# A change to a kernel

A Trainium2 kernel in Tile for eight cores. Each change is traced through the code before it is run; then its result is given, and at the end why.

## The inputs

From the reference program:

~~~python
D_MODEL = 2048
BATCH = 1
SEQ = 512
DEPTH = 2
NORM_EPS = 1e-6
BLOCK = 128
LRU_WIDTH = 1024
LRU_BLOCKS = 8
LRU_BLOCK_DIM = LRU_WIDTH // LRU_BLOCKS
CONV_WIDTH = 4
LRU_C = 8.0
SWA_Q_HEADS = 16
SWA_KV_HEADS = 2
SWA_HEAD_DIM = 64
SWA_GROUP = SWA_Q_HEADS // SWA_KV_HEADS
SWA_WIDTH = SWA_Q_HEADS * SWA_HEAD_DIM
SWA_KV_WIDTH = SWA_KV_HEADS * SWA_HEAD_DIM
WINDOW = 128
EVEN_SPLITS = [LRU_WIDTH, LRU_WIDTH, SWA_WIDTH, SWA_KV_WIDTH, SWA_KV_WIDTH, SWA_WIDTH]
EVEN_IN = sum(EVEN_SPLITS)
EVEN_MIX = LRU_WIDTH + SWA_WIDTH
MLA_HEADS = 8
MLA_Q_RANK = 768
MLA_KV_RANK = 512
MLA_NOPE = 128
MLA_ROPE = 64
MLA_V = 128
MLA_WIDTH = MLA_HEADS * MLA_V
ROPE_THETA = 10000.0
DIFF_HEADS = 8
DIFF_QK = 64
DIFF_V = 2 * DIFF_QK
DIFF_QK_WIDTH = DIFF_HEADS * 2 * DIFF_QK
DIFF_WIDTH = DIFF_HEADS * DIFF_V
DIFF_LAYER_IDX = 1
DIFF_LAMBDA_INIT = 0.8 - 0.6 * math.exp(-0.3 * DIFF_LAYER_IDX)
ODD_IN = sum(ODD_SPLITS)
ODD_MIX = MLA_WIDTH + DIFF_WIDTH
~~~

The reference program's inputs, by name, type and shape, before any split over the cores:

~~~text
x: bfloat16 [1, 512, 2048]
norm_gains: bfloat16 [2, 2048]
final_norm_gain: bfloat16 [2048]
l0_w_in: bfloat16 [2048, 4352]
l0_conv_w: bfloat16 [4, 1024]
l0_conv_b: bfloat16 [1024]
l0_gate_x_w: bfloat16 [8, 128, 128]
l0_gate_x_b: bfloat16 [8, 128]
l0_gate_a_w: bfloat16 [8, 128, 128]
l0_gate_a_b: bfloat16 [8, 128]
l0_lru_lambda: bfloat16 [1024]
l0_sinks: bfloat16 [16]
l0_w_out: bfloat16 [2048, 2048]
l1_w_in: bfloat16 [2048, 6464]
l1_q_norm: bfloat16 [768]
l1_w_uq: bfloat16 [768, 1536]
l1_kv_norm: bfloat16 [512]
l1_w_ukv: bfloat16 [512, 2048]
l1_lambda_q1: bfloat16 [64]
l1_lambda_k1: bfloat16 [64]
l1_lambda_q2: bfloat16 [64]
l1_lambda_k2: bfloat16 [64]
l1_subln: bfloat16 [128]
l1_w_out: bfloat16 [2048, 2048]
~~~

## The kernel

This version passes the check below. Parts that the changes do not touch are left out, as marked.

~~~python
import math
import ml_dtypes
import numpy as np
import concourse.bass as bass
from concourse import mybir
from concourse.replica_groups import get_cc_xor_peer_info
AL = mybir.AluOpType
AF = mybir.ActivationFunctionType
AX = mybir.AxisListType
BF = mybir.dt.bfloat16
F16 = mybir.dt.float16
F32 = mybir.dt.float32
I32 = mybir.dt.int32
ALLC = ("core_a", "core_b", "hbm")
LAMBDA_INIT = 0.8 - 0.6 * math.exp(-0.3)
NEG = -1e9
def input_shard_spec():
    return {
        "final_norm_gain": (ALLC,),
        "l0_conv_w": (None, ALLC),
        "l0_conv_b": (ALLC,),
        "l0_gate_x_w": (ALLC, None, None),
# ... lines 23 to 34 left out
def _consts():
# ... lines 36 to 45 left out
    csq = np.concatenate([cos, cos, -sin, sin], 0).astype(np.float32)
    tk = np.zeros((96, 1024), np.float32)
    sel = np.zeros((96, 258), np.float32)
    for r in range(8):
# ... lines 50 to 61 left out
        sel[12 * r + 10, 257] = sel[12 * r + 11, 257] = 1.0
    return cb, csq, tk, sel.astype(np.float16)
def kernel(tc, ins, outs):
    nc = tc.nc
# ... lines 66 to 74 left out
    with tc.sbuf_pool(name="sb", bufs=1) as sb, tc.psum_pool(name="ps", bufs=1) as ps:
        def TB(shape, dt, name):
            return sb.tile(shape, dt, name=name)
        p0c = tc.sbuf_pool(name="p0", bufs=1)
        p0 = p0c.__enter__()
        def T0(shape, dt, name):
            return p0.tile(shape, dt, name=name)
        def PA(name, dt=F32):
            return ps.tile([128, 512], dt, name=name, tag="A", bufs=4)
        def PS(name, dt=F32):
            return ps.tile([128, 512 if dt == F32 else 1024], dt, name=name, tag="S", bufs=2)
        def PT(name, dt=F32):
            return ps.tile([128, 512 if dt == F32 else 1024], dt, name=name, tag="T", bufs=2)
        x_d = ins["x"][0].rearrange("(t p) d -> p t d", p=128)
        w0 = ins["l0_w_in"][:].rearrange("(k p) c -> p k c", p=128)
        w1 = ins["l1_w_in"][:].rearrange("(k p) c -> p k c", p=128)
        prm = TB([32, 128], BF, "prm")
        nc.vector.memset(prm[:], 0.0)
        lamc = TB([128, 1], BF, "lamc")
        nc.scalar.dma_start(lamc[:], ins["l0_lru_lambda"][:, None])
        cb = TB([128, 384], BF, "cb")
        nc.scalar.dma_start(cb[:], cb_d[:])
        nc.scalar.dma_start(prm[0:16, :], ins["norm_gains"][0].rearrange("(r c) -> r c", c=128))
        identb = cb[:, 0:128]
        xn = T0([128, 4, 2048], BF, "xn")
        wx = T0([128, 16, 128], BF, "wx")
        wq = T0([128, 16, 128], BF, "wq")
        wkv = T0([128, 16, 128], BF, "wkv")
        def ldx(j):
            nc.sync.dma_start(xn[:, :, 256 * j:256 * j + 256], x_d[:, :, 256 * j:256 * j + 256])
        for j in range(4):
            ldx(j)
        nc.sync.dma_start(wx[:, 0:8, :], w0[:, 0:8, bass.ds(pid * 128, 128)])
# ... lines 108 to 112 left out
        nc.sync.dma_start(wq[:], w0[:, :, bass.ds(pid * 128 + 2048, 128)])
        nc.gpsimd.dma_start(prm[16:20, :], ins["l0_conv_w"][:])
        nc.gpsimd.dma_start(prm[20:21, :], ins["l0_conv_b"][None, :])
        nc.gpsimd.dma_start(prm[21:22, :], ins["l0_gate_x_b"][:])
        nc.gpsimd.dma_start(prm[22:23, :], ins["l0_gate_a_b"][:])
        nc.gpsimd.dma_start(prm[24:25, :], ins["l1_subln"][None, :])
        wgx = TB([128, 128], BF, "wgx")
        wga = TB([128, 128], BF, "wga")
        nc.gpsimd.dma_start(wgx[:], ins["l0_gate_x_w"][0])
        nc.gpsimd.dma_start(wga[:], ins["l0_gate_a_w"][0])
        rows = TB([1, 1024], BF, "rows")
        nc.gpsimd.dma_start(rows[0:1, 160:162], ins["l0_sinks"][None, :])
        wlg = T0([128, 16, 128], BF, "wlg")
        nc.sync.dma_start(wlg[:], w0[:, :, bass.ds(pid * 128 + 1024, 128)])
        wsg = T0([128, 16, 128], BF, "wsg")
        nc.sync.dma_start(wsg[:], w0[:, :, bass.ds(pid * 128 + 3328, 128)])
        nc.sync.dma_start(rows[0:1, 0:96], ins["l1_q_norm"][None, :])
        nc.sync.dma_start(rows[0:1, 96:160], ins["l1_kv_norm"][None, :])
        nc.sync.dma_start(rows[0:1, 256:512], ins["final_norm_gain"][None, :])
        for i, n in enumerate(("l1_lambda_q1", "l1_lambda_k1", "l1_lambda_q2", "l1_lambda_k2")):
            nc.sync.dma_start(rows[0:1, 512 + 64 * i:576 + 64 * i], ins[n][None, :])
        xo = T0([128, 4, 256], BF, "xo")
        nc.sync.dma_start(xo[:], x_d[:, :, bass.ds(pid * 256, 256)])
        g1r = TB([2, 128], BF, "g1r")
        nc.sync.dma_start(g1r[:], ins["norm_gains"][1].rearrange("(r c) -> r c", c=128)[bass.ds(pid * 2, 2), :])
        wo0 = T0([128, 16, 256], BF, "wo0")
        nc.sync.dma_start(wo0[:], ins["l0_w_out"][:].rearrange("(k p) c -> p k c", p=128))
        wlat = TB([128, 16, 168], BF, "wlat")
        nc.sync.dma_start(wlat[:, :, 0:96], w1[:, :, bass.ds(pid * 96, 96)])
        nc.sync.dma_start(wlat[:, :, 96:160], w1[:, :, bass.ds(pid * 64 + 768, 64)])
        nc.sync.dma_start(wlat[:, :, 160:168], w1[:, :, bass.ds(pid * 8 + 1280, 8)])
        wl1 = {n: sb.tile([128, 16, 128], BF, name="w_" + n) for n in ("dq", "dk", "dv", "mg", "dg")}
        wl1_off = {"dq": 2368, "dk": 3392, "dv": 4416, "mg": 1344, "dg": 5440}
        wuq = TB([128, 6, 256], BF, "wuq")
        wukv = TB([128, 4, 256], BF, "wukv")
        wo1 = TB([128, 16, 256], BF, "wo1")
        sel = TB([96, 258], F16, "sel")
        def gated(dst, src, after):
            if after is not None:
                idx = tuple([slice(0, 1)] + [0] * (len(dst.shape) - 2) + [slice(0, 1)])
                nc.gpsimd.tensor_copy(dst[idx], after)
            nc.sync.dma_start(dst, src)
        def load_w1(n, after):
            gated(wl1[n][:], w1[:, :, bass.ds(pid * 128 + wl1_off[n], 128)], after)
        load_w1("dq", None)
        load_w1("dk", None)
        ya_all = TB([128, 8, 512], F16, "ya_all")
        yb_all = TB([128, 8, 512], F16, "yb_all")
# ... lines 161 to 164 left out
        gkv = TB([128, 4, 512], F16, "gkv")
        g3 = TB([96, 512], F16, "g3")
        yd_all = ya_all
        rcv = [hxf[t // 2][:, 2064 * (t % 2):2064 * (t % 2) + 2064].bitcast(F32).rearrange("p (r f) -> p r f", r=8) for t in range(4)]
        for h in hxf:
            nc.gpsimd.memset(h[:, 4096:4128], 0.0)
        identh = TB([128, 128], F16, "identh")
        onesf = TB([128, 128], F32, "onesf")
        onesb = TB([128, 128], BF, "onesb")
        p1_box = []
        def newton(v, n, name, scale, eps):
            vv = sb.tile([128, n], F32, name=name + "_v")
            nc.vector.tensor_scalar(vv[:], v, scale, eps, op0=AL.mult, op1=AL.add)
            y = sb.tile([128, n], F32, name=name + "_y")
            nc.vector.tensor_scalar(y[:].bitcast(I32), vv[:].bitcast(I32), -0.5, 1597463007.0, op0=AL.mult, op1=AL.add)
            a = sb.tile([128, n], F32, name=name + "_a")
            for _ in range(2):
                nc.vector.scalar_tensor_tensor(a[:], y[:], -0.5, y[:], op0=AL.mult, op1=AL.mult)
                nc.vector.tensor_tensor(a[:], a[:], vv[:], op=AL.mult)
                nc.vector.scalar_tensor_tensor(y[:], a[:], 1.5, y[:], op0=AL.add, op1=AL.mult)
            return y, vv
        def bcast_cols(col, name):
            hl = sb.tile([128, 2, 4], BF, name=name + "_hl")
            nc.vector.tensor_copy(hl[:, 0, :], col)
            nc.vector.tensor_tensor(hl[:, 1, :], col, hl[:, 0, :], op=AL.subtract)
            p = PT(name + "_p")
            for t in range(4):
                for e in range(2):
                    nc.tensor.matmul(p[:, 128 * t:128 * t + 128], lhsT=hl[:, e, t:t + 1].to_broadcast([128, 128]), rhs=identb, start=(e == 0), stop=(e == 1))
            r = (p1_box[0] if p1_box else sb).tile([128, 512], F32, name=name)
            nc.scalar.copy(r[:], p[:])
            return r
        with tc.manual_schedule(engines={mybir.EngineType.PE}), tc.collective(
            replica_groups=groups,
            shared_outs=[t[:] for t in (ya_all, yb_all, hxf[0], hxf[1], ssq_all, gq, gkv, g3)],
            sems=17,
        ) as cc:
            sems = iter(cc.sems)
            def allgather(dst, src, pattern, **sizes):
                s = next(sems)
                inc = cc.remote_dma_broadcast_einops(dst, src, remote_sem=s, repeat=pattern, sizes=sizes or None)
                cc.wait_inc(s, inc, acquire=[dst])
            queue = []
            def push(cost, fn):
                queue.append((cost, fn))
            def fill(n):
                while queue and (n > 0 or queue[0][0] == 0):
                    c, fn = queue.pop(0)
                    fn()
                    n -= c
            def drain():
                fill(10 ** 6)
            def mm_t(dst, w, kt, rhs, st, sp):
                nc.tensor.matmul(dst[:], lhsT=w[:, kt, :], rhs=rhs, start=st, stop=sp)
            epsc = TB([128, 1], F32, "epsc")
            nc.vector.memset(epsc[:], 1e-6)
            nc.vector.memset(onesf[:], 1.0)
            nc.vector.memset(onesb[:], 1.0)
            nc.vector.tensor_copy(identh[:], identb)
            g0p = PT("g0p", BF)
            nc.tensor.transpose(g0p[:, 0:16], prm[0:16, :], identb[0:16, 0:16])
            g0c = TB([128, 16], F32, "g0c")
            nc.vector.tensor_copy(g0c[:], g0p[:, 0:16])
            hT = T0([128, 16, 512], BF, "hT")
            pzx = PA("pzx")
            ssq0 = TB([128, 4, 3], F32, "ssq0")
            sqj = T0([128, 1024], BF, "sqj")
            sqv = T0([128, 1024], BF, "sqv")
            sp4 = TB([128, 2], F32, "sp4")
            nc.scalar.activation(sp4[:, 0:1], lamc[:], AF.Softplus, scale=-1.0)
            nc.scalar.activation(sqj[:, 0:1], sp4[:, 0:1], AF.Sqrt)
            nc.vector.tensor_scalar(sp4[:, 1:2], sp4[:, 0:1], -4.0, None, op0=AL.mult)
            nc.vector.tensor_scalar(sp4[:, 0:1], sp4[:, 0:1], 4.0, None, op0=AL.mult)
            def xtr(j):
# ... lines 239 to 246 left out
                if j in (3, 5, 7):
                    c0, c1 = {3: (0, 1024), 5: (1024, 1536), 7: (1536, 2048)}[j]
                    for t in range(4):
                        if j != 5 and t == 3:
                            nc.vector.tensor_tensor_reduce(out=sqv[:, 0:c1 - c0], in0=xn[:, t, c0:c1], in1=xn[:, t, c0:c1], scale=1.0, scalar=0.0,
                                                           op0=AL.mult, op1=AL.add, accum_out=ssq0[:, t, j // 2 - 1:j // 2])
                        else:
                            nc.scalar.activation(sqj[:, 0:c1 - c0], xn[:, t, c0:c1], AF.Square, accum_out=ssq0[:, t, j // 2 - 1:j // 2])
            def zx(kt):
                mm_t(pzx, wx, kt, hT[:, kt, :], kt == 0, kt == 15)
            for j in range(4):
                xtr(j)
            kz = T0([128, 2, 512], F16, "kz")
            nc.gpsimd.memset(kz[:], 0.0)
            vz = T0([128, 4, 2, 128], F16, "vz")
            nc.gpsimd.memset(vz[:], 0.0)
            xin = T0([128, 516], F16, "xin")
            nc.gpsimd.memset(xin[:, 0:3], 0.0)
# ... lines 265 to 299 left out
                    def f(t=t, k4=k4):
                        for kt in range(4 * k4, 4 * k4 + 4):
                            nc.tensor.matmul(pzkv[:, 128 * t:128 * t + 128], lhsT=hT[:, kt, 128 * t:128 * t + 128], rhs=wkv[:, kt, :], start=(kt == 0), stop=(kt == 15))
                    push(1, f)
            kk = T0([128, 4, 128], F16, "kk")
            def kv_out():
                zkv = pzkv[:].rearrange("p (t c) -> p t c", t=4)
                r0b = r0[:].unsqueeze(2).to_broadcast([128, 4, 64])
                nc.vector.tensor_tensor(kk[:, :, 0:64], zkv[:, :, 0:64], r0b, op=AL.mult)
                nc.vector.tensor_tensor(vz[:, :, 0, 0:64], zkv[:, :, 64:128], r0b, op=AL.mult)
                nc.gpsimd.tensor_copy(kk[:, :, 64:128], kk[:, :, 0:64])
                nc.gpsimd.tensor_copy(vz[:, :, 1, 64:128], vz[:, :, 0, 0:64])
            push(0, kv_out)
            def k_tr():
                ktp = PT("ktp", F16)
                for t in range(4):
                    nc.tensor.transpose(ktp[:, 128 * t:128 * t + 128], kk[:, t, :], identh[:])
                nc.scalar.copy(kz[0:64, 0, :], ktp[0:64, 0:512])
                nc.vector.tensor_copy(kz[64:128, 1, :], ktp[64:128, 0:512])
# ... lines 319 to 361 left out
            def ya_out():
                nc.vector.tensor_tensor(gl[:], pzl[:], rb0[:], op=AL.mult)
                nc.scalar.activation(tl[:], gl[:], AF.Tanh, scale=0.5)
                nc.vector.scalar_tensor_tensor(gl[:], tl[:], 1.0, gl[:], op0=AL.add, op1=AL.mult)
                nc.vector.scalar_tensor_tensor(ya[:], hh[:], 0.5, gl[:], op0=AL.mult, op1=AL.mult)
                allgather(ya_all[:], ya[:], "R p f -> S p R f")
# ... lines 368 to 371 left out
            def gs_out():
                nc.vector.tensor_tensor(gs[:], pzs[:], rb0[:], op=AL.mult)
                nc.scalar.activation(ts_[:], gs[:], AF.Tanh, scale=0.5)
                nc.vector.scalar_tensor_tensor(gs[:], ts_[:], 1.0, gs[:], op0=AL.add, op1=AL.mult)
# ... lines 376 to 398 left out
            def swa_tr(n):
                tpp = PT("tpp", F16)
                lo = 0 if n else 128
                for h in range(2):
                    for b in range(lo // 128, 2):
                        nc.tensor.transpose(tpp[:, 256 * h + 128 * b:256 * h + 128 * b + 128], pw[:, n, h, 128 * b:128 * b + 128], identh[:])
                if n:
                    nc.scalar.copy(pwT[:, n, :, :].rearrange("p a b -> p (a b)"), tpp[:, 0:512])
                else:
                    for h in range(2):
                        nc.vector.tensor_copy(pwT[:, n, 2 * h + 1, :], tpp[:, 256 * h + 128:256 * h + 256])
            def swa_pv(n):
                todo = [(h, b) for h in range(2) for b in range(0 if n else 1, 2)]
                for i, (h, b) in enumerate(todo):
                    nc.tensor.matmul(po[:, 128 * n:128 * n + 128], lhsT=vz[:, n - 1 + b, h, :], rhs=pwT[:, n, 2 * h + b, :], start=(i == 0), stop=(i == len(todo) - 1))
            px = {}
            def px_res(m):
                px[m] = PA("px%d" % m)
                for t in range(4):
                    nc.tensor.matmul(px[m][:, 128 * t:128 * t + 128], lhsT=xo[:, t, 128 * m:128 * m + 128], rhs=identb, start=(t == 0), stop=False)
            def px_a(m, r):
                nc.tensor.matmul(px[m][:], lhsT=wo0[:, r, 128 * m:128 * m + 128], rhs=ya_all[:, r, :], start=False, stop=False)
# ... lines 421 to 483 left out
            dkz = TB([128, 2, 512], F16, "dkz")
            nc.gpsimd.memset(dkz[:], 0.0)
            p0c.__exit__(None, None, None)
            p1c = tc.sbuf_pool(name="p1", bufs=1, reuse_waits="tile")
            p1 = p1c.__enter__()
            p1_box.append(p1)
            def T1(shape, dt, name):
                return p1.tile(shape, dt, name=name)
            csq = T1([128, 512], F32, "csq")
            tk = T1([96, 1024], F32, "tk")
            plat = [PA("plat0"), PA("plat1")]
            pdq, pdk = PA("pdq"), PA("pdk")
            pdv = {}
            def latd(t):
                return plat[t // 2][:, 168 * (t % 2):168 * (t % 2) + 168]
            def nat(m, r, dst, w, n, per):
                for t in range(4):
                    nc.tensor.matmul(dst(t), lhsT=hx[m][:, r, 128 * t:128 * t + 128], rhs=w[:, 2 * r + m, :n],
                                     start=(m == 0 and r == 0 and t % per == 0), stop=(m == 1 and r == 7 and t % per == per - 1))
            def tra(m, r, dst, w):
                mm_t(dst, w, 2 * r + m, hx[m][:, r, :], m == 0 and r == 0, m == 1 and r == 7)
            def lat_m(m):
                for r in range(8):
                    nat(m, r, latd, wlat, 168, 2)
            def dv_m(m, r):
                if m == 0 and r == 0:
                    pdv["p"] = PA("pdv")
                nat(m, r, lambda t: pdv["p"][:, 128 * t:128 * t + 128], wl1["dv"], 128, 4)
            sc_m = 192.0 ** -0.5
            lat_m(0)
            for r in range(8):
                tra(0, r, pdq, wl1["dq"])
            for r in range(8):
                tra(0, r, pdk, wl1["dk"])
            lat_m(1)
            for r in range(4):
                tra(1, r, pdq, wl1["dq"])
            ps1 = PT("ps1")
            for t in range(4):
                nc.tensor.matmul(ps1[:, t:t + 1], lhsT=ssq_all[:, 128 * t:128 * t + 128], rhs=onesf[0:8, 0:1], start=True, stop=True)
            r1, _ = newton(ps1[:, 0:4], 4, "nr1", 1.0 / 2048, 1e-6)
            r1s = T1([128, 4], F32, "r1s")
            nc.vector.tensor_tensor(r1s[:], r1[:], inv0[:], op=AL.mult)
            for r in range(4, 8):
                tra(1, r, pdq, wl1["dq"])
            for r in range(4):
                tra(1, r, pdk, wl1["dk"])
            rb1 = bcast_cols(r1s[:], "rb1")
            gated(wuq[:, :, 0:192], ins["l1_w_uq"][:].rearrange("(p t) c -> p t c", t=6), r1s[0:1, 1:2])
            gated(wukv[:], ins["l1_w_ukv"][:].rearrange("(p t) c -> p t c", t=4), r1s[0:1, 2:3])
            gated(csq[:], csq_d[:], r1s[0:1, 0:1])
            gated(tk[:], tk_d[:], r1s[0:1, 1:2])
            gated(sel[:], sel_d[:], r1s[0:1, 2:3])
            nc.gpsimd.tensor_copy(wuq[:, :, 192:224], wuq[:, :, 160:192])
            nc.gpsimd.tensor_copy(wuq[:, :, 224:256], wuq[:, :, 128:160])
            lath = T1([128, 4, 172], F16, "lath")
            lss = T1([128, 4, 2], F32, "lss")
# ... lines 541 to 543 left out
            for t in range(4):
                nc.scalar.activation(lsj[:, 0:96], latd(t)[:, 0:96], AF.Square, scale=r1s[:, t:t + 1], accum_out=lss[:, t, 0:1])
                nc.scalar.activation(lsj[:, 0:64], latd(t)[:, 96:160], AF.Square, scale=r1s[:, t:t + 1], accum_out=lss[:, t, 1:2])
            for i in range(2):
                nc.vector.tensor_tensor(lath[:, 2 * i:2 * i + 2, 160:168], plat[i][:, 0:336].rearrange("p (t c) -> p t c", t=2)[:, :, 160:168],
                                        r1s[:, 2 * i:2 * i + 2].unsqueeze(2).to_broadcast([128, 2, 8]), op=AL.mult)
            lh = lath[:, :, 168:172].rearrange("p t (a b) -> p t a b", b=2)
            nc.vector.tensor_copy(lh[:, :, :, 0], lss[:])
            nc.vector.tensor_tensor(lh[:, :, :, 1], lss[:], lh[:, :, :, 0], op=AL.subtract)
            sA, sB = T1([96, 512], F16, "sA"), T1([76, 512], F16, "sB")
            for r in range(4, 8):
                tra(1, r, pdk, wl1["dk"])
# ... lines 556 to 561 left out
            for t in range(4):
                nc.tensor.transpose(tpl[0:96, 128 * t:128 * t + 128], lath[:, t, 0:96], identh[:])
            nc.vector.tensor_copy(sA[:], tpl[0:96, 0:512])
            allgather(gq[:], sA[:], "R (i t) s -> S (R i) t s", t=6)
            dv = T1([128, 4, 128], F16, "dv")
            for m in range(2):
                for r in range(8):
                    push(1, lambda m=m, r=r: dv_m(m, r))
            push(0, lambda: nc.vector.tensor_tensor(dv[:], pdv["p"][:].rearrange("p (t c) -> p t c", t=4), r1s[:].unsqueeze(2).to_broadcast([128, 4, 128]), op=AL.mult))
            def lat_b():
                tplb = PT("tplb", F16)
                for t in range(4):
                    nc.tensor.transpose(tplb[0:76, 128 * t:128 * t + 128], lath[:, t, 96:172], identh[:])
                nc.scalar.copy(sB[:], tplb[0:76, 0:512])
                allgather(gkv[:], sB[0:64, :], "R (i t) s -> S (R i) t s", t=4)
                allgather(g3[:], sB[64:76, :], "R p s -> S (R p) s")
            pdg = PA("pdg")
            for m in range(2):
                for r in range(8):
                    push(1, lambda m=m, r=r: nat(m, r, lambda t: pdg[:, 128 * t:128 * t + 128], wl1["dg"], 128, 4))
            gd, td = T1([128, 4, 128], F32, "gd"), T1([128, 4, 128], F32, "td")
            def gd_out():
                nc.vector.tensor_tensor(gd[:], pdg[:].rearrange("p (t c) -> p t c", t=4), r1s[:].unsqueeze(2).to_broadcast([128, 4, 128]), op=AL.mult)
                nc.scalar.activation(td[:], gd[:], AF.Tanh, scale=0.5)
                nc.vector.scalar_tensor_tensor(gd[:], td[:], 1.0, gd[:], op0=AL.add, op1=AL.mult)
            push(0, gd_out)
            pqn, pqr, pkn, pvm, pmg = {}, {}, {}, {}, {}
            qn, qr, kn, krT = (T1([128, 512], F16, n) for n in ("qn", "qr", "kn", "krT"))
            vm = T1([128, 4, 128], F16, "vm")
            rr = {}
            gm, tm = T1([128, 512], F32, "gm"), T1([128, 512], F32, "tm")
            def stats():
                psl = PT("psl")
                for t in range(4):
                    nc.tensor.matmul(psl[:, 2 * t:2 * t + 2], lhsT=g3[:, 128 * t:128 * t + 128], rhs=sel[:, 256:258], start=True, stop=True)
                lsv = T1([128, 2, 4], F32, "lsv")
                pslv = psl[:, 0:8].rearrange("p (t a) -> p t a", a=2)
                nc.vector.tensor_scalar(lsv[:, 0, :], pslv[:, :, 0], 1.0 / 768, None, op0=AL.mult)
                nc.vector.tensor_scalar(lsv[:, 1, :], pslv[:, :, 1], 1.0 / 512, None, op0=AL.mult)
                rr["rqk"], _ = newton(lsv[:].rearrange("p a t -> p (a t)"), 8, "nrq", 1.0, 1e-6)
            def stats_b():
                rqk = rr["rqk"]
                rr["q"] = bcast_cols(rqk[:, 0:4], "rbq")
                rr["k"] = bcast_cols(rqk[:, 4:8], "rbk")
                rr["csr"] = T1([128, 512], F32, "csr")
                nc.gpsimd.tensor_tensor(rr["csr"][:], csq[:], rr["q"][:], op=AL.mult)
            krc = T1([96, 2, 512], F16, "krc")
            def kr_pre():
                nc.gpsimd.tensor_tensor(krc[:, 0, :], g3[:], tk[:, 0:512], op=AL.mult)
                nc.gpsimd.tensor_tensor(krc[:, 1, :], g3[:], tk[:, 512:1024], op=AL.mult)
            def kr():
                pkr = PT("pkr")
                nc.tensor.matmul(pkr[:], lhsT=sel[:, 0:128], rhs=krc[:, 0, :], start=True, stop=False)
                nc.tensor.matmul(pkr[:], lhsT=sel[:, 128:256], rhs=krc[:, 1, :], start=False, stop=True)
                nc.scalar.copy(krT[:], pkr[:])
            def up(box, name, w, c0, g, t, nt):
                if t == 0:
                    box["p"] = PA(name)
                nc.tensor.matmul(box["p"][:], lhsT=w[:, t, c0:c0 + 128], rhs=g[:, t, :], start=(t == 0), stop=(t == nt - 1))
            push(0, kr_pre)
            for t in range(6):
                push(1, lambda t=t: up(pqn, "pqn", wuq, 0, gq, t, 6))
            for t in range(4):
                push(1, lambda t=t: up(pkn, "pkn", wukv, 0, gkv, t, 4))
            push(1, stats_b)
            push(0, lambda: nc.vector.scalar_tensor_tensor(qn[:], pqn["p"][:], sc_m, rr["q"][:], op0=AL.mult, op1=AL.mult))
            push(0, lambda: nc.vector.tensor_tensor(kn[:], pkn["p"][:], rr["k"][:], op=AL.mult))
            for t in range(6):
                push(1, lambda t=t: up(pqr, "pqr", wuq, 128, gq, t, 6))
            push(0, lambda: nc.vector.scalar_tensor_tensor(qr[:], pqr["p"][:], sc_m, rr["csr"][:], op0=AL.mult, op1=AL.mult))
            push(1, kr)
            for m in range(2):
                for r in range(8):
                    def f(m=m, r=r):
                        if m == 0 and r == 0:
                            pmg["p"] = PA("pmg")
                        tra(m, r, pmg["p"], wl1["mg"])
                    push(1, f)
            def gm_out():
                nc.vector.tensor_tensor(gm[:], pmg["p"][:], rb1[:], op=AL.mult)
                nc.scalar.activation(tm[:], gm[:], AF.Tanh, scale=0.5)
                nc.vector.scalar_tensor_tensor(gm[:], tm[:], 1.0, gm[:], op0=AL.add, op1=AL.mult)
            push(0, gm_out)
            for s_ in range(4):
                def f(s_=s_):
                    if s_ == 0:
                        pvm["p"] = PA("pvm")
                    for t in range(4):
                        nc.tensor.matmul(pvm["p"][:, 128 * s_:128 * s_ + 128], lhsT=gkv[:, t, 128 * s_:128 * s_ + 128], rhs=wukv[:, t, 128:256], start=(t == 0), stop=(t == 3))
                push(1, f)
            push(0, lambda: nc.vector.tensor_tensor(vm[:], pvm["p"][:].rearrange("p (t c) -> p t c", t=4), rr["rqk"][:, 4:8].unsqueeze(2).to_broadcast([128, 4, 128]), op=AL.mult))
            pod = {}
            pd_ = T1([128, 2, 4, 512], F16, "pd_")
            std = T1([128, 4, 8], F32, "std")
            aT = T1([128, 4, 512], F16, "aT")
            od = T1([128, 4, 128], F32, "od")
            odq = T1([128, 128], F32, "odq")
            def diff_sc(i):
                n = 128 * (i + 1)
                sc2 = []
                for c in range(2):
                    sc = PS("scd")
                    sc2.append(sc)
                    nc.tensor.matmul(sc[:, 0:n], lhsT=dqT[:, 128 * i:128 * i + 128], rhs=dkz[:, c, 0:n], start=True, stop=False)
                    nc.tensor.matmul(sc[:, n - 128:n], lhsT=identb, rhs=cb[:, 256:384], start=False, stop=True)
                    nc.vector.tensor_reduce(std[:, i, c:c + 1], sc[:, 0:n], axis=AX.X, op=AL.max, negate=True)
                    nc.scalar.activation(pd_[:, c, i, 0:n], sc[:, 0:n], AF.Exp, bias=std[:, i, c:c + 1], accum_out=std[:, i, 2 + c:3 + c])
                nc.vector.reciprocal(std[:, i, 4:6], std[:, i, 2:4])
                nc.vector.scalar_tensor_tensor(std[:, i, 6:7], std[:, i, 5:6], nlam[:, 0:1], std[:, i, 2:3], op0=AL.mult, op1=AL.mult)
                nc.vector.scalar_tensor_tensor(pd_[:, 0, i, 0:n], pd_[:, 1, i, 0:n], std[:, i, 6:7], pd_[:, 0, i, 0:n], op0=AL.mult, op1=AL.add)
            def diff_tr(i):
                n = 128 * (i + 1)
                tpd = PT("tpd", F16)
                for b in range(i + 1):
                    nc.tensor.transpose(tpd[:, 128 * b:128 * b + 128], pd_[:, 0, i, 128 * b:128 * b + 128], identh[:])
                nc.scalar.copy(aT[:, i, 0:n], tpd[:, 0:n])
            def diff_pv(i):
                if not pod:
                    pod["p"] = PA("pod")
                for b in range(i + 1):
                    nc.tensor.matmul(pod["p"][:, 128 * i:128 * i + 128], lhsT=aT[:, i, 128 * b:128 * b + 128], rhs=dv[:, b, :], start=(b == 0), stop=(b == i))
                nc.vector.tensor_scalar(od[:, i, :], pod["p"][:, 128 * i:128 * i + 128], std[:, i, 4:5], None, op0=AL.mult)
                nc.scalar.activation(odq[:], od[:, i, :], AF.Square, accum_out=std[:, i, 7:8])
            fill(5)
            diff_sc(3)
            fill(3)
            lat_b()
            load_w1("mg", sB[0:1, 3:4])
            gated(wo1[:], ins["l1_w_out"][:].rearrange("(k p) c -> p k c", p=128), sB[0:1, 4:5])
            fill(7)
            diff_sc(2)
            fill(7)
            diff_tr(3)
            fill(5)
            diff_pv(3)
            diff_sc(1)
            fill(4)
            diff_tr(2)
            stats()
            fill(4)
            diff_pv(2)
            diff_sc(0)
            fill(4)
            diff_tr(1)
            fill(4)
            diff_pv(1)
            diff_tr(0)
            fill(4)
            diff_pv(0)
            rd, _ = newton(std[:, :, 7], 4, "nrd", 1.0 / 128, 1e-6)
            nc.vector.tensor_tensor(od[:], od[:], gd[:], op=AL.mult)
            ydn = T1([128, 4, 128], F16, "ydn")
            nc.vector.tensor_tensor(ydn[:], od[:], rd[:].unsqueeze(2).to_broadcast([128, 4, 128]), op=AL.mult)
            yd = T1([128, 512], F16, "yd")
            def yd_out():
                tpy = PT("tpy", F16)
                for t in range(4):
                    nc.tensor.transpose(tpy[:, 128 * t:128 * t + 128], ydn[:, t, :], identh[:])
                nc.vector.tensor_scalar(yd[:], tpy[:, 0:512], subl[:, 0:1], None, op0=AL.mult)
                allgather(yd_all[:], yd[:], "R p f -> S p R f")
            pm = T1([128, 4, 512], F16, "pm")
            pmT = T1([128, 4, 512], F16, "pmT")
            stm = T1([128, 4, 4], F32, "stm")
            yc = [T1([128, 128], F16, "yc%d" % t) for t in range(4)]
            yc_t = yb_all[:].rearrange("p r f -> p (r f)").rearrange("p (t r f) -> p t r f", t=4, r=8)
            pf = {}
            def mla_sc(i):
                n = 128 * (i + 1)
                q0 = slice(128 * i, 128 * i + 128)
                sc = PS("scm")
                nc.tensor.matmul(sc[:, 0:n], lhsT=qn[:, q0], rhs=kn[:, 0:n], start=True, stop=False)
                nc.tensor.matmul(sc[:, 0:n], lhsT=qr[:, q0], rhs=krT[:, 0:n], start=False, stop=False)
                nc.tensor.matmul(sc[:, n - 128:n], lhsT=identb, rhs=cb[:, 256:384], start=False, stop=True)
                nc.vector.tensor_reduce(stm[:, i, 0:1], sc[:, 0:n], axis=AX.X, op=AL.max, negate=True)
                nc.scalar.activation(pm[:, i, 0:n], sc[:, 0:n], AF.Exp, bias=stm[:, i, 0:1], accum_out=stm[:, i, 1:2])
                nc.vector.reciprocal(stm[:, i, 1:2], stm[:, i, 1:2])
                nc.vector.tensor_scalar(pm[:, i, 0:n], pm[:, i, 0:n], stm[:, i, 1:2], None, op0=AL.mult)
            def mla_tr(i):
                n = 128 * (i + 1)
                tpm = PT("tpm", F16)
                for b in range(i + 1):
                    nc.tensor.transpose(tpm[:, 128 * b:128 * b + 128], pm[:, i, 128 * b:128 * b + 128], identh[:])
                nc.scalar.copy(pmT[:, i, 0:n], tpm[:, 0:n])
            def mla_pv(i):
                q0 = slice(128 * i, 128 * i + 128)
                poc = PT("poc")
                for b in range(i + 1):
                    nc.tensor.matmul(poc[:, 0:128], lhsT=vm[:, b, :], rhs=pmT[:, i, 128 * b:128 * b + 128], start=(b == 0), stop=(b == i))
                nc.vector.scalar_tensor_tensor(yc[i][:], poc[:, 0:128], 0.5, gm[:, q0], op0=AL.mult, op1=AL.mult)
                allgather(yc_t[:, i], yc[i][:], "R p f -> S p R f")
            def pf_d(t, r4):
                tt = slice(128 * t, 128 * t + 128)
                if r4 == 0:
                    pf[t] = PA("pf%d" % t)
                    for m in range(2):
                        nc.tensor.matmul(pf[t][:, 128 * m:128 * m + 128], lhsT=x1b[:, m, tt], rhs=identb, start=(m == 0), stop=False)
                for r in range(4 * r4, 4 * r4 + 4):
                    nc.tensor.matmul(pf[t][:, 0:256], lhsT=yd_all[:, r, tt], rhs=wo1[:, 8 + r, :], start=False, stop=False)
            out_d = out[0].rearrange("(t p) d -> t p d", p=128)
            snd = [rcv[t][:, 0, :] for t in range(4)]
            def gather_to_rank0(t):
                s = next(sems)
                for arm in tc.SwitchCoreId([mybir.EngineType.Pool], n=128):
                    rank = arm.logical % 8
                    if rank:
                        peer = get_cc_xor_peer_info(arm.logical, rank)
                        cc.remote_dma(rcv[t][:, rank, :], snd[t], remote_sem=s, pid=peer.peer_pid,
                                      routing_id=peer.peer_routing_id, dma_engine_mask=peer.peer_dma_mask)
                    else:
                        total = 0
                        for r in range(1, 8):
                            total += get_cc_xor_peer_info(arm.logical + r, r).peer_dma_mask.bit_count()
                        cc.wait_inc(s, total, acquire=[rcv[t]])
            fsq = T1([128, 256], F32, "fsq")
            fst = T1([128, 4], F32, "fst")
            def fin(t):
                for r in range(8):
                    nc.tensor.matmul(pf[t][:, 0:256], lhsT=yc_t[:, t, r, :], rhs=wo1[:, r, :], start=False, stop=(r == 7))
                nc.vector.tensor_tensor(snd[t][:, 0:128].bitcast(BF), pf[t][:, 0:256], gbc[:, 256:512], op=AL.mult)
                nc.scalar.activation(fsq[:], pf[t][:, 0:256], AF.Square, accum_out=snd[t][:, 128:129])
                gather_to_rank0(t)
            def fin_b(t):
                nc.vector.tensor_reduce(fst[:, t:t + 1], rcv[t][:, :, 128], axis=AX.X, op=AL.add)
                rf = T1([128, 1], F32, "rf%d" % t)
                nc.scalar.activation(rf[:], fst[:, t:t + 1], AF.Sqrt, bias=epsc[:, 0:1], scale=1.0 / 2048)
                nc.vector.reciprocal(rf[:], rf[:])
                ob = p1.tile([128, 8, 256], BF, name="ob%d" % t)
                nc.vector.tensor_scalar(ob[:], rcv[t][:, :, 0:128].bitcast(BF), rf[:, 0:1], None, op0=AL.mult)
                nc.sync.dma_start(out_d[t], ob[:].rearrange("p r c -> p (r c)"))
            for t in (3, 2, 1, 0):
                for r4 in range(2):
                    push(2, lambda t=t, r4=r4: pf_d(t, r4))
            fill(7)
            mla_sc(3)
            mla_sc(2)
            fill(3)
            yd_out()
            fill(14)
            mla_tr(3)
            mla_sc(1)
            fill(2)
            mla_pv(3)
            mla_tr(2)
            mla_sc(0)
            fill(2)
            mla_pv(2)
            mla_tr(1)
            fill(2)
            mla_pv(1)
            mla_tr(0)
            fill(2)
            mla_pv(0)
            drain()
            nc.scalar.activation(fsq[:, 0:1], stm[:, 0, 1:2], AF.Sqrt)
            with tc.manual_schedule(engines={mybir.EngineType.PE, mybir.EngineType.DVE, mybir.EngineType.Activation}):
                for t in (3, 2, 1, 0):
                    fin(t)
                for t in (3, 2, 1, 0):
                    fin_b(t)
            p1c.__exit__(None, None, None)
~~~

## The check

Each version is built for the chip and then run in the instruction-level simulator with its race detector on. The run must end, and the outputs must be finite and agree with the reference within bounds. A version can fail by a data race, a semaphore race, a deadlock, NaN or inf, wrong values, a read of memory that it has not written, or a refusal by the build. The simulator fills memory that was never written with NaN and refuses most reads of bytes that still belong to an earlier tile. Tile gives a tile its slot at its first write; tiles of one tag take their slots in the order in which the code first writes them, while other ready work may be reordered; a deadlock over slots is found when the kernel is built.

## Change 1, to the kernel above

~~~diff
--- before.py
+++ after.py
@@ -91,10 +91,10 @@
         prm = TB([32, 128], BF, "prm")
         nc.vector.memset(prm[:], 0.0)
         lamc = TB([128, 1], BF, "lamc")
-        nc.scalar.dma_start(lamc[:], ins["l0_lru_lambda"][:, None])
         cb = TB([128, 384], BF, "cb")
         nc.scalar.dma_start(cb[:], cb_d[:])
         nc.scalar.dma_start(prm[0:16, :], ins["norm_gains"][0].rearrange("(r c) -> r c", c=128))
+        nc.scalar.dma_start(lamc[:], ins["l0_lru_lambda"][:, None])
         identb = cb[:, 0:128]
         xn = T0([128, 4, 2048], BF, "xn")
         wx = T0([128, 16, 128], BF, "wx")
@@ -171,18 +171,14 @@
         identh = TB([128, 128], F16, "identh")
         onesf = TB([128, 128], F32, "onesf")
         onesb = TB([128, 128], BF, "onesb")
+        mhalf = TB([128, 4], F32, "mhalf")
         p1_box = []
-        def newton(v, n, name, scale, eps):
+        def rsq(v, n, name, scale):
             vv = sb.tile([128, n], F32, name=name + "_v")
-            nc.vector.tensor_scalar(vv[:], v, scale, eps, op0=AL.mult, op1=AL.add)
+            nc.vector.tensor_scalar(vv[:], v, scale, 1e-6, op0=AL.mult, op1=AL.add)
             y = sb.tile([128, n], F32, name=name + "_y")
-            nc.vector.tensor_scalar(y[:].bitcast(I32), vv[:].bitcast(I32), -0.5, 1597463007.0, op0=AL.mult, op1=AL.add)
-            a = sb.tile([128, n], F32, name=name + "_a")
-            for _ in range(2):
-                nc.vector.scalar_tensor_tensor(a[:], y[:], -0.5, y[:], op0=AL.mult, op1=AL.mult)
-                nc.vector.tensor_tensor(a[:], a[:], vv[:], op=AL.mult)
-                nc.vector.scalar_tensor_tensor(y[:], a[:], 1.5, y[:], op0=AL.add, op1=AL.mult)
-            return y, vv
+            nc.gpsimd.tensor_tensor(y[:], vv[:], mhalf[:, 0:n], op=AL.pow)
+            return y
         def bcast_cols(col, name):
             hl = sb.tile([128, 2, 4], BF, name=name + "_hl")
             nc.vector.tensor_copy(hl[:, 0, :], col)
@@ -197,7 +193,7 @@
         with tc.manual_schedule(engines={mybir.EngineType.PE}), tc.collective(
             replica_groups=groups,
             shared_outs=[t[:] for t in (ya_all, yb_all, hxf[0], hxf[1], ssq_all, gq, gkv, g3)],
-            sems=17,
+            sems=20,
         ) as cc:
             sems = iter(cc.sems)
             def allgather(dst, src, pattern, **sizes):
@@ -218,6 +214,7 @@
                 nc.tensor.matmul(dst[:], lhsT=w[:, kt, :], rhs=rhs, start=st, stop=sp)
             epsc = TB([128, 1], F32, "epsc")
             nc.vector.memset(epsc[:], 1e-6)
+            nc.gpsimd.memset(mhalf[:], -0.5)
             nc.vector.memset(onesf[:], 1.0)
             nc.vector.memset(onesb[:], 1.0)
             nc.vector.tensor_copy(identh[:], identb)
@@ -521,7 +518,7 @@
             ps1 = PT("ps1")
             for t in range(4):
                 nc.tensor.matmul(ps1[:, t:t + 1], lhsT=ssq_all[:, 128 * t:128 * t + 128], rhs=onesf[0:8, 0:1], start=True, stop=True)
-            r1, _ = newton(ps1[:, 0:4], 4, "nr1", 1.0 / 2048, 1e-6)
+            r1 = rsq(ps1[:, 0:4], 4, "nr1", 1.0 / 2048)
             r1s = T1([128, 4], F32, "r1s")
             nc.vector.tensor_tensor(r1s[:], r1[:], inv0[:], op=AL.mult)
             for r in range(4, 8):
@@ -596,15 +593,13 @@
                     nc.tensor.matmul(psl[:, 2 * t:2 * t + 2], lhsT=g3[:, 128 * t:128 * t + 128], rhs=sel[:, 256:258], start=True, stop=True)
                 lsv = T1([128, 2, 4], F32, "lsv")
                 pslv = psl[:, 0:8].rearrange("p (t a) -> p t a", a=2)
-                nc.vector.tensor_scalar(lsv[:, 0, :], pslv[:, :, 0], 1.0 / 768, None, op0=AL.mult)
-                nc.vector.tensor_scalar(lsv[:, 1, :], pslv[:, :, 1], 1.0 / 512, None, op0=AL.mult)
-                rr["rqk"], _ = newton(lsv[:].rearrange("p a t -> p (a t)"), 8, "nrq", 1.0, 1e-6)
+                nc.vector.tensor_scalar(lsv[:, 0, :], pslv[:, :, 0], 1.0 / 768, 1e-6, op0=AL.mult, op1=AL.add)
+                nc.vector.tensor_scalar(lsv[:, 1, :], pslv[:, :, 1], 1.0 / 512, 1e-6, op0=AL.mult, op1=AL.add)
+                rr["rqk"] = T1([128, 8], F32, "rqk")
+                nc.gpsimd.tensor_tensor(rr["rqk"][:, 4:8], lsv[:, 1, :], mhalf[:], op=AL.pow)
+                nc.gpsimd.tensor_tensor(rr["rqk"][:, 0:4], lsv[:, 0, :], mhalf[:], op=AL.pow)
             def stats_b():
-                rqk = rr["rqk"]
-                rr["q"] = bcast_cols(rqk[:, 0:4], "rbq")
-                rr["k"] = bcast_cols(rqk[:, 4:8], "rbk")
-                rr["csr"] = T1([128, 512], F32, "csr")
-                nc.gpsimd.tensor_tensor(rr["csr"][:], csq[:], rr["q"][:], op=AL.mult)
+                rr["k"] = bcast_cols(rr["rqk"][:, 4:8], "rbk")
             krc = T1([96, 2, 512], F16, "krc")
             def kr_pre():
                 nc.gpsimd.tensor_tensor(krc[:, 0, :], g3[:], tk[:, 0:512], op=AL.mult)
@@ -621,14 +616,14 @@
             push(0, kr_pre)
             for t in range(6):
                 push(1, lambda t=t: up(pqn, "pqn", wuq, 0, gq, t, 6))
+            push(0, lambda: nc.scalar.mul(qn[:], pqn["p"][:], sc_m))
             for t in range(4):
                 push(1, lambda t=t: up(pkn, "pkn", wukv, 0, gkv, t, 4))
             push(1, stats_b)
-            push(0, lambda: nc.vector.scalar_tensor_tensor(qn[:], pqn["p"][:], sc_m, rr["q"][:], op0=AL.mult, op1=AL.mult))
             push(0, lambda: nc.vector.tensor_tensor(kn[:], pkn["p"][:], rr["k"][:], op=AL.mult))
             for t in range(6):
                 push(1, lambda t=t: up(pqr, "pqr", wuq, 128, gq, t, 6))
-            push(0, lambda: nc.vector.scalar_tensor_tensor(qr[:], pqr["p"][:], sc_m, rr["csr"][:], op0=AL.mult, op1=AL.mult))
+            push(0, lambda: nc.vector.scalar_tensor_tensor(qr[:], pqr["p"][:], sc_m, csq[:], op0=AL.mult, op1=AL.mult))
             push(1, kr)
             for m in range(2):
                 for r in range(8):
@@ -681,44 +676,19 @@
                 for b in range(i + 1):
                     nc.tensor.matmul(pod["p"][:, 128 * i:128 * i + 128], lhsT=aT[:, i, 128 * b:128 * b + 128], rhs=dv[:, b, :], start=(b == 0), stop=(b == i))
                 nc.vector.tensor_scalar(od[:, i, :], pod["p"][:, 128 * i:128 * i + 128], std[:, i, 4:5], None, op0=AL.mult)
-                nc.scalar.activation(odq[:], od[:, i, :], AF.Square, accum_out=std[:, i, 7:8])
-            fill(5)
-            diff_sc(3)
-            fill(3)
-            lat_b()
-            load_w1("mg", sB[0:1, 3:4])
-            gated(wo1[:], ins["l1_w_out"][:].rearrange("(k p) c -> p k c", p=128), sB[0:1, 4:5])
-            fill(7)
-            diff_sc(2)
-            fill(7)
-            diff_tr(3)
-            fill(5)
-            diff_pv(3)
-            diff_sc(1)
-            fill(4)
-            diff_tr(2)
-            stats()
-            fill(4)
-            diff_pv(2)
-            diff_sc(0)
-            fill(4)
-            diff_tr(1)
-            fill(4)
-            diff_pv(1)
-            diff_tr(0)
-            fill(4)
-            diff_pv(0)
-            rd, _ = newton(std[:, :, 7], 4, "nrd", 1.0 / 128, 1e-6)
-            nc.vector.tensor_tensor(od[:], od[:], gd[:], op=AL.mult)
+                nc.scalar.activation(odq[:], od[:, i, :], AF.Square, scale=128.0 ** -0.5, accum_out=std[:, i, 7:8])
+                nc.vector.tensor_scalar(std[:, i, 7:8], std[:, i, 7:8], 1e-6, None, op0=AL.add)
+                nc.gpsimd.tensor_tensor(rd[:, i:i + 1], std[:, i, 7:8], mhalf[:, 0:1], op=AL.pow)
+                nc.vector.scalar_tensor_tensor(ydn[:, i, :], od[:, i, :], rd[:, i:i + 1], gd[:, i, :], op0=AL.mult, op1=AL.mult)
+            rd = T1([128, 4], F32, "rd")
             ydn = T1([128, 4, 128], F16, "ydn")
-            nc.vector.tensor_tensor(ydn[:], od[:], rd[:].unsqueeze(2).to_broadcast([128, 4, 128]), op=AL.mult)
-            yd = T1([128, 512], F16, "yd")
-            def yd_out():
+            yd = [T1([128, 128], F16, "yd%d" % t) for t in range(4)]
+            yd_t = yd_all[:].rearrange("p r f -> p (r f)").rearrange("p (t r f) -> p t r f", t=4, r=8)
+            def yd_out(i):
                 tpy = PT("tpy", F16)
-                for t in range(4):
-                    nc.tensor.transpose(tpy[:, 128 * t:128 * t + 128], ydn[:, t, :], identh[:])
-                nc.vector.tensor_scalar(yd[:], tpy[:, 0:512], subl[:, 0:1], None, op0=AL.mult)
-                allgather(yd_all[:], yd[:], "R p f -> S p R f")
+                nc.tensor.transpose(tpy[:, 0:128], ydn[:, i, :], identh[:])
+                nc.scalar.activation(yd[i][:], tpy[:, 0:128], AF.Copy, scale=subl[:, 0:1])
+                allgather(yd_t[:, i], yd[i][:], "R p f -> S p R f")
             pm = T1([128, 4, 512], F16, "pm")
             pmT = T1([128, 4, 512], F16, "pmT")
             stm = T1([128, 4, 4], F32, "stm")
@@ -733,7 +703,8 @@
                 nc.tensor.matmul(sc[:, 0:n], lhsT=qr[:, q0], rhs=krT[:, 0:n], start=False, stop=False)
                 nc.tensor.matmul(sc[:, n - 128:n], lhsT=identb, rhs=cb[:, 256:384], start=False, stop=True)
                 nc.vector.tensor_reduce(stm[:, i, 0:1], sc[:, 0:n], axis=AX.X, op=AL.max, negate=True)
-                nc.scalar.activation(pm[:, i, 0:n], sc[:, 0:n], AF.Exp, bias=stm[:, i, 0:1], accum_out=stm[:, i, 1:2])
+                nc.vector.tensor_tensor(stm[:, i, 0:1], stm[:, i, 0:1], rr["rqk"][:, i:i + 1], op=AL.mult)
+                nc.scalar.activation(pm[:, i, 0:n], sc[:, 0:n], AF.Exp, bias=stm[:, i, 0:1], scale=rr["rqk"][:, i:i + 1], accum_out=stm[:, i, 1:2])
                 nc.vector.reciprocal(stm[:, i, 1:2], stm[:, i, 1:2])
                 nc.vector.tensor_scalar(pm[:, i, 0:n], pm[:, i, 0:n], stm[:, i, 1:2], None, op0=AL.mult)
             def mla_tr(i):
@@ -756,7 +727,7 @@
                     for m in range(2):
                         nc.tensor.matmul(pf[t][:, 128 * m:128 * m + 128], lhsT=x1b[:, m, tt], rhs=identb, start=(m == 0), stop=False)
                 for r in range(4 * r4, 4 * r4 + 4):
-                    nc.tensor.matmul(pf[t][:, 0:256], lhsT=yd_all[:, r, tt], rhs=wo1[:, 8 + r, :], start=False, stop=False)
+                    nc.tensor.matmul(pf[t][:, 0:256], lhsT=yd_t[:, t, r, :], rhs=wo1[:, 8 + r, :], start=False, stop=False)
             out_d = out[0].rearrange("(t p) d -> t p d", p=128)
             snd = [rcv[t][:, 0, :] for t in range(4)]
             def gather_to_rank0(t):
@@ -788,34 +759,69 @@
                 ob = p1.tile([128, 8, 256], BF, name="ob%d" % t)
                 nc.vector.tensor_scalar(ob[:], rcv[t][:, :, 0:128].bitcast(BF), rf[:, 0:1], None, op0=AL.mult)
                 nc.sync.dma_start(out_d[t], ob[:].rearrange("p r c -> p (r c)"))
-            for t in (3, 2, 1, 0):
-                for r4 in range(2):
-                    push(2, lambda t=t, r4=r4: pf_d(t, r4))
-            fill(7)
+            fill(5)
+            diff_sc(3)
+            fill(6)
+            lat_b()
+            load_w1("mg", sB[0:1, 3:4])
+            gated(wo1[:], ins["l1_w_out"][:].rearrange("(k p) c -> p k c", p=128), sB[0:1, 4:5])
+            fill(5)
+            diff_sc(2)
+            fill(5)
+            diff_tr(3)
+            fill(4)
+            diff_pv(3)
+            diff_sc(1)
+            fill(4)
+            diff_tr(2)
+            stats()
+            fill(5)
+            diff_pv(2)
+            diff_sc(0)
+            fill(4)
+            diff_tr(1)
+            yd_out(3)
+            fill(4)
+            diff_pv(1)
+            diff_tr(0)
+            fill(4)
+            diff_pv(0)
+            yd_out(2)
+            fill(6)
             mla_sc(3)
             mla_sc(2)
+            fill(4)
+            yd_out(1)
             fill(3)
-            yd_out()
-            fill(14)
             mla_tr(3)
             mla_sc(1)
-            fill(2)
-            mla_pv(3)
+            yd_out(0)
+            fill(4)
             mla_tr(2)
             mla_sc(0)
-            fill(2)
+            drain()
+            nc.scalar.activation(fsq[:, 0:1], stm[:, 0, 1:2], AF.Sqrt)
+            pf_d(3, 0)
+            mla_pv(3)
             mla_pv(2)
             mla_tr(1)
-            fill(2)
+            pf_d(3, 1)
             mla_pv(1)
             mla_tr(0)
-            fill(2)
+            pf_d(2, 0)
             mla_pv(0)
-            drain()
-            nc.scalar.activation(fsq[:, 0:1], stm[:, 0, 1:2], AF.Sqrt)
+            pf_d(2, 1)
             with tc.manual_schedule(engines={mybir.EngineType.PE, mybir.EngineType.DVE, mybir.EngineType.Activation}):
-                for t in (3, 2, 1, 0):
-                    fin(t)
-                for t in (3, 2, 1, 0):
-                    fin_b(t)
+                fin(3)
+                pf_d(1, 0)
+                pf_d(1, 1)
+                fin(2)
+                pf_d(0, 0)
+                pf_d(0, 1)
+                fin(1)
+                fin_b(3)
+                fin(0)
+                fin_b(2)
+                fin_b(1)
+                fin_b(0)
             p1c.__exit__(None, None, None)
~~~

### Trace

1. The diff, hunk by hunk.
   - The `lamc` DMA moves behind the `cb` and `prm` DMAs on the Activation queue.
   - `newton` becomes `rsq`: one GpSimd `pow` against the new tile `mhalf` [128,4].
   - `sems` goes from 17 to 20.
   - `mhalf` is memset to -0.5 on GpSimd.
   - `r1` comes from `rsq`.
   - `stats` puts eps into `lsv` and makes `rqk` by two `pow` calls; `stats_b` keeps only `rr["k"]`.
   - `qn` becomes `nc.scalar.mul` ahead of `pkn`; `qr` uses `csq` directly.
   - `diff_pv` gains the norm and the write of `ydn[:, i, :]`; `yd_out` becomes per-tile, with four `yd` tiles and `yd_t`.
   - `mla_sc` scales by `rqk[:, i:i+1]`; `pf_d` reads `yd_t`.
   - The schedule is rewritten: the diff/MLA order, the `fill` counts, and direct `pf_d`, `fin`, `fin_b` calls.

2. `lamc`. Its printed reader is the Softplus into `sp4`, still after the DMA in program order. Tile derives the wait from the tile. Closed.

3. `mhalf` and `pow`. `nc.gpsimd.memset(mhalf[:], -0.5)` precedes the first printed `rsq` call. In `rsq`, `vv` and `y` are SBUF tiles; the PSUM operand `ps1` is read by the VectorE `tensor_scalar`. In `stats`, VectorE reads `psl`, and GpSimd reads only `lsv` and `mhalf`. In `diff_pv`, GpSimd reads `std`, in SBUF. The Trainium skill's PSUM page bars GpSimd from PSUM, and no new GpSimd operand is there. Widths match: `mhalf[:, 0:4]` for `r1`, 4 columns each for `rqk`, 1 for `rd`. Whether any left-out line still calls `newton` cannot be seen; all printed calls are replaced.

4. Semaphores. The single `yd` allgather becomes four, so three more are taken with `next(sems)`: 17 + 3 = 20. Each gather has its own semaphore. Closed.

5. `yd_t` shapes. `yd_all` is [128, 8, 512], 4096 elements flat, and 4·8·128 = 4096. `yd_t[:, i]` is [128, 8, 128], occupying flat columns 1024·i to 1024·i+1023, so the four gathers are disjoint. `pf_d` reads `yd_t[:, t, r, :]`, [128,128] as lhsT, against `wo1[:, 8 + r, :]`. The indexing agrees.

6. Scores. With `qn` and `qr` unscaled by the q statistic, the row factor `rqk[:, i]` is applied in the Exp `scale` and to the negated max. `rqk[:, 0:4]` holds the q value of token 128·t + p, and score row p of tile i is that token. The factor is positive, so the max carries over. The mask entries stay hugely negative after scaling unless the factor is tiny. The values are equivalent.

7. Queue costs. In push order, with cumulative cost:
   - `dv_m` 1–16, then the zero-cost write of `dv`;
   - `pdg` matmuls 17–32, then zero-cost `gd_out` and `kr_pre`;
   - `pqn` 33–38, then the `qn` scaling;
   - `pkn` 39–42, `stats_b` 43, then `kn`;
   - `pqr` 44–49, then `qr`; `kr` 50;
   - `pmg` 51–66, then `gm_out`; `pvm` 67–70, then `vm`.

   `fill(n)` runs items until n is spent and then any zero-cost items at the head. If something older were still queued, every item would only come later.

8. New schedule against those numbers.
   - `fill(5)` reaches 5; `diff_sc(3)`.
   - `fill(6)` reaches 11; `lat_b` and its two gated loads.
   - `fill(5)` reaches 16, and `dv` is written; `diff_sc(2)`.
   - `fill(5)` reaches 21; `diff_tr(3)`.
   - `fill(4)` reaches 25; `diff_pv(3)`.
   - `diff_sc(1)`, `fill(4)` reaches 29; `diff_tr(2)`, `stats()`.
   - `fill(5)` reaches 34, passing 32, where `gd_out` runs; `diff_pv(2)`.

9. What does `diff_pv(3)` read at cost 25? `aT[:, 3, ...]` was written by `diff_tr(3)`, `dv` at 16, and `std[:, 3, 4:5]` by `diff_sc(3)`. `rd` and `ydn` are assigned before the first call, so the closure resolves. `rd[:, 3:4]` is written by `pow` just before use. The remaining operand is in
   `nc.vector.scalar_tensor_tensor(ydn[:, i, :], od[:, i, :], rd[:, i:i + 1], gd[:, i, :], op0=AL.mult, op1=AL.mult)`.

10. Who writes `gd` before that? The tile is made by `gd, td = T1([128, 4, 128], F32, "gd"), ...`, and its printed writers are the two VectorE lines in `gd_out`, the first being `nc.vector.tensor_tensor(gd[:], pdg[:]...)`. `gd_out` is queued behind all 16 `pdg` queue items and runs at cost 32. At cost 25 only 9 of those 16 have been issued. So the `diff_pv(3)` instruction is traced before any write of `gd`.

11. Could an order elsewhere rescue it? Tile takes dependencies from trace order: a read followed by a write is a write-after-read, so `gd_out` would be held behind the read, not moved ahead. No memset of `gd` is printed, and `gd` is used in no printed code before its creation. In the removed code the product `od[:] * gd[:]` stood after `diff_pv(0)`, when the cumulative fill was 5+3+7+7+5+4+4+4+4+4 = 47, beyond 32. That placement was what satisfied the need, and the diff moved the product into `diff_pv` without moving `gd_out`. The read therefore hits bytes of `gd` that nothing has written, on every schedule.

12. The later `diff_pv` calls. `diff_pv(2)` comes at 34, after `gd_out` at 32. `diff_pv(1)` comes at 34+4+4 = 42 and `diff_pv(0)` at 46. Recounting from step 8: 34, `fill(4)` to 38, `diff_tr(1)`, `yd_out(3)`, `fill(4)` to 42, `diff_pv(1)`, `fill(4)` to 46, `diff_pv(0)`. All three see a written `gd`; only tile 3 is at fault.

13. Other ordering. `stats()` is traced at 29, before `stats_b` at 43, so `rr["rqk"]` exists. `lat_b` at 11 precedes `kr_pre` at 32 and `stats`. After `diff_pv(0)` at 46, `fill(6)` reaches 52, past `kr` at 50, so `mla_sc(3)` finds `qn`, `qr`, `kn` and `krT` written. `fill(4)`, `fill(3)`, `fill(4)` reach 63, and `drain()` finishes at 70 before `mla_pv` needs `vm` and `gm`.

14. Tag "A", 4 banks. `pod` is held from 25 until `diff_pv(0)` at 46. Beside it live `pdg` (done at 32), `pqn` (done at 38), `pkn` (read after 43) and `pqr` (read at 49), never more than four at once. `pmg` and `pvm` end by the drain. Then `pf3`, `pf2`, `pf1` and `pf0` take one bank each, four in all. No slot cycle appears.

15. Weighing. Semaphore count, shapes, operand legality and tag "A" hold as far as printed. A possible leftover `newton` call is unseen and carries no weight. The certain fault is the `gd[:, 3, :]` read in `diff_pv(3)` at cost 25, seven queue items before `gd_out`. The forecast is a failure as a read of memory never written; if the simulator instead let the bytes through as NaN fill, NaN would follow, but the unwritten read is met first.

Verdict before the run: it reads memory that it has not written, or goes out of bounds (chance of passing: 4 in 100).

### Result

The version read memory that it had not written, or went out of bounds.

~~~text
concourse.bass_interp.WorkerFailure: Worker process crashed during simulation: 1 (exit code 1), 2 (exit code 1), 3 (exit code 1), 4 (exit code 1), 5 (exit code 1), 6 (exit code 1), 7 (exit code 1), 8 (exit code 1)
Worker 1 raised RuntimeError: Attempt to read data for sbuf tensor gd_912 (id: 102) accessed memory that's potentially conflicting with
- xn_112 (line 81, id: 9)
(The other workers' errors are in this exception's `raised`, and on stderr.)
~~~

## Trying a fix

Steps 9 to 11 found it: the message's `gd_912` is `gd`, whose `gd[:, 3, :]` `diff_pv(3)` reads at cost 25 before `gd_out` at 32. The conflicting `xn_112` is the earlier tile whose bytes `gd` occupies, still unclaimed because no write of `gd` came first.

~~~diff
--- before.py
+++ after.py
@@ -771,5 +771,4 @@
             diff_tr(3)
             fill(4)
-            diff_pv(3)
             diff_sc(1)
             fill(4)
@@ -777,4 +776,5 @@
             stats()
             fill(5)
+            diff_pv(3)
             diff_pv(2)
             diff_sc(0)
~~~

`fill(5)` now carries the queue from 29 to 34, past `gd_out` at 32, before any `diff_pv`; `yd_out(3)` still follows, at 38. `pod` is now first written after `pqn`, but at most four banks of tag "A" are live, since `pdg` ends with `gd_out`. All other queue positions stay. The main risk is a second fault behind the first: the never-executed gathers, bounds or left-out lines. The patch itself adds little risk. Chance of passing: 82 in 100.

The patched version passed the check.

The pass confirms that tile 3's read of `gd` at 34 is legal and that moving `pod` behind `pqn` blocks nothing; the patched version was not run on a chip. It cures the fault and keeps the per-tile norm and gathers. It gives up the early slot of the whole `diff_pv(3)`, although only its last line needed `gd`. Raising the `fill(4)` before the call to `fill(11)` would also reach 32, but was not run.

## Why change 1 failed

Rule, from the code, the stated check and the message: for most reads, a tile must be written, in trace order, before it is read. Tile orders a later write behind the earlier read, so no schedule helps. Before the change the product with `gd` stood after `diff_pv(0)`, when the fills summed to 47.

By the code a chip would be harmed too: `ydn` for tile 3 would be computed from leftover bytes in place of the gate. Not run.

The trace in hindsight. Step 10 decided it, with the counts of steps 7 and 8, which recount correctly; step 12's 34, 42 and 46 for the later calls hold too. Step 15's aside that the bytes might come "through as NaN fill" does not fit the message, which names an earlier tile, so leftover data was likely; it carried no weight. Steps 11 and 15 also speak of bytes that nothing has written: no write of `gd` had reached them, but the refusal was of bytes that may still belong to that earlier tile. Step 3 could not see whether left-out lines still called `newton`; the patched version leaves `rsq` alone and passes, so none broke the run. The pass also bears out steps 4 to 6: semaphores, gather shapes and score scaling. It bears out step 14's tag "A" only with `pod` held from 34, since step 14's start at 25 was moved. No second fault showed.

To carry over. When a change moves a read into a function called earlier, add up the queue costs and the fill counts to see whether the deferred closure that writes that tile has run by that call.
